# Four-deep gather buffers and row-index tiles for the routed-expert token fetch, with the fetch and index steps issued earlier

A Trainium2 kernel in raw Bass, reviewed for correctness before it was run.

## The reference

~~~python
import math
import jax, jax.numpy as jnp
from jax import lax
import numpy as np
D_MODEL = 1024
BATCH = 1
SEQ = 1024
DEPTH = 1
N_MIXERS = 2
N_LAYERS_A = (DEPTH + N_MIXERS - 1) // N_MIXERS
N_LAYERS_B = DEPTH // N_MIXERS
N_META = 16
D_RNN = D_MODEL
N_LRU_BLOCKS = 4
LRU_BLOCK = D_RNN // N_LRU_BLOCKS
CONV_WIDTH = 4
LRU_C = 8.0
HEAD_DIM = 64
N_Q_HEADS = D_MODEL // HEAD_DIM
N_KV_HEADS = 4
Q_PER_KV = N_Q_HEADS // N_KV_HEADS
WINDOW = 128
QKV_WIDTH = (N_Q_HEADS + 2 * N_KV_HEADS) * HEAD_DIM
N_BUCKETS = 32
MAX_EXACT = N_BUCKETS // 2
MAX_DISTANCE = WINDOW
N_EXPERTS = 64
TOP_K = 8
N_GROUPS = 8
TOPK_GROUPS = 4
D_EXPERT = 256
D_SHARED = 256
ROUTED_SCALE = 2.5
EXPERT_BLOCK = 256
ALPHA = (2 * DEPTH) ** 0.25
BETA = (8 * DEPTH) ** -0.25
LN_EPS = 1e-5
kernel_name = "hybrid_rglru_swa_sink_moe_deepnorm"
def _layer_norm(z, g, b):
    zf = z.astype(jnp.float32)
    mu = jnp.mean(zf, axis=-1, keepdims=True)
    var = jnp.mean(jnp.square(zf - mu), axis=-1, keepdims=True)
    out = (zf - mu) * lax.rsqrt(var + LN_EPS) * g.astype(jnp.float32) + b.astype(jnp.float32)
    return out.astype(z.dtype)
def _linear_combine(c1, c2):
    a1, b1 = c1
    a2, b2 = c2
    return a1 * a2, a2 * b1 + b2
def _rglru_mixer(h, w_in, b_in, conv_w, conv_b, w_gates, b_gates, a_param, w_out):
    B, L, _ = h.shape
    u = h @ w_in + b_in
    y = jax.nn.gelu(u[..., :D_RNN], approximate=True)
    xr = u[..., D_RNN:]
    xp = jnp.pad(xr, ((0, 0), (CONV_WIDTH - 1, 0), (0, 0)))
    xc = conv_b + xp[:, 0:L] * conv_w[0]
    for k in range(1, CONV_WIDTH):
        xc = xc + xp[:, k:k + L] * conv_w[k]
    g = jnp.einsum('blnc,ncd->blnd', xc.reshape(B, L, N_LRU_BLOCKS, LRU_BLOCK), w_gates) + b_gates
    gate_x = jax.nn.sigmoid(g[..., :LRU_BLOCK].astype(jnp.float32)).reshape(B, L, D_RNN)
    gate_a = jax.nn.sigmoid(g[..., LRU_BLOCK:].astype(jnp.float32)).reshape(B, L, D_RNN)
    log_a = -LRU_C * gate_a * jax.nn.softplus(-a_param.astype(jnp.float32))
    a = jnp.exp(log_a)
    mult = jnp.sqrt(-jnp.expm1(2.0 * log_a))
    bx = xc.astype(jnp.float32) * gate_x * mult
    _, hs = lax.associative_scan(_linear_combine, (a, bx), axis=1)
    return (y * hs.astype(h.dtype)) @ w_out
def _t5_bucket(d):
    d = jnp.maximum(d, 0)
    df = jnp.maximum(d, 1).astype(jnp.float32)
    large = MAX_EXACT + (jnp.log(df / MAX_EXACT) / math.log(MAX_DISTANCE / MAX_EXACT)
                         * (N_BUCKETS - MAX_EXACT)).astype(jnp.int32)
    large = jnp.minimum(large, N_BUCKETS - 1)
    return jnp.where(d < MAX_EXACT, d, large)
def _rel_bias(rel_table, d):
    b = rel_table[_t5_bucket(d)]
    return jnp.moveaxis(b, -1, 0).reshape(N_KV_HEADS, Q_PER_KV, *d.shape).astype(jnp.float32)
def _sink_attend(s, mask, sinks_hg, v):
    s = jnp.where(mask, s, -jnp.inf)
    sink = sinks_hg[None, :, :, None, None]
    m = jnp.maximum(jnp.max(s, axis=-1, keepdims=True), sink)
    p = jnp.exp(s - m)
    denom = jnp.sum(p, axis=-1, keepdims=True) + jnp.exp(sink - m)
    return jnp.einsum('bhgqk,bkhd->bqhgd', (p / denom).astype(v.dtype), v)
def _swa_mixer(h, w_qkv, sinks, w_o, rel_table):
    B, L, _ = h.shape
    n_blocks = (L - N_META) // WINDOW
    qkv = h @ w_qkv
    q = (qkv[..., :N_Q_HEADS * HEAD_DIM] * HEAD_DIM ** -0.5).reshape(B, L, N_KV_HEADS, Q_PER_KV, HEAD_DIM)
    k = qkv[..., N_Q_HEADS * HEAD_DIM:(N_Q_HEADS + N_KV_HEADS) * HEAD_DIM].reshape(B, L, N_KV_HEADS, HEAD_DIM)
    v = qkv[..., (N_Q_HEADS + N_KV_HEADS) * HEAD_DIM:].reshape(B, L, N_KV_HEADS, HEAD_DIM)
    sinks_hg = sinks.astype(jnp.float32).reshape(N_KV_HEADS, Q_PER_KV)
    qm, km, vm = q[:, :N_META], k[:, :N_META], v[:, :N_META]
    d_mm = jnp.arange(N_META)[:, None] - jnp.arange(N_META)[None, :]
    s_mm = jnp.einsum('bqhgd,bkhd->bhgqk', qm, km).astype(jnp.float32) + _rel_bias(rel_table, d_mm)
    o_meta = _sink_attend(s_mm, d_mm >= 0, sinks_hg, vm)
    def to_blocks(t):
        return jnp.moveaxis(t[:, N_META:].reshape(B, n_blocks, WINDOW, *t.shape[2:]), 1, 0)
    qb, kb, vb = to_blocks(q), to_blocks(k), to_blocks(v)
    kp = jnp.concatenate([jnp.zeros_like(kb[:1]), kb[:-1]], axis=0)
    vp = jnp.concatenate([jnp.zeros_like(vb[:1]), vb[:-1]], axis=0)
    qi = jnp.arange(WINDOW)[:, None]
    kj = jnp.arange(2 * WINDOW)[None, :]
    d_loc = WINDOW + qi - kj
    in_win = (d_loc >= 0) & (d_loc < WINDOW)
    in_cur = kj >= WINDOW
    m_idx = jnp.arange(N_META)[None, :]
    meta_vis = jnp.ones((WINDOW, N_META), dtype=bool)
    def block(args):
        n, q_n, kp_n, kc_n, vp_n, vc_n = args
        keys = jnp.concatenate([km, kp_n, kc_n], axis=1)
        vals = jnp.concatenate([vm, vp_n, vc_n], axis=1)
        d = jnp.concatenate([N_META + n * WINDOW + qi - m_idx, d_loc], axis=1)
        mask = jnp.concatenate([meta_vis, in_win & ((n > 0) | in_cur)], axis=1)
        s = jnp.einsum('bqhgd,bkhd->bhgqk', q_n, keys).astype(jnp.float32) + _rel_bias(rel_table, d)
        return _sink_attend(s, mask, sinks_hg, vals)
    o_blk = lax.map(block, (jnp.arange(n_blocks), qb, kp, kb, vp, vb))
    o_real = jnp.moveaxis(o_blk, 0, 1).reshape(B, L - N_META, N_Q_HEADS * HEAD_DIM)
    o = jnp.concatenate([o_meta.reshape(B, N_META, N_Q_HEADS * HEAD_DIM), o_real], axis=1)
    return o @ w_o
def _swiglu(x, w_gu, w_down):
    f = w_down.shape[0]
    gu = x @ w_gu
    return (jax.nn.silu(gu[..., :f]) * gu[..., f:]) @ w_down
def _route(xt, router_w, router_bias):
    n = xt.shape[0]
    scores = jax.nn.sigmoid(xt.astype(jnp.float32) @ router_w.astype(jnp.float32))
    choice = scores + router_bias.astype(jnp.float32)
    grp = choice.reshape(n, N_GROUPS, N_EXPERTS // N_GROUPS)
    grp_score = jnp.sum(lax.top_k(grp, 2)[0], axis=-1)
    _, gidx = lax.top_k(grp_score, TOPK_GROUPS)
    gmask = jnp.any(gidx[..., :, None] == jnp.arange(N_GROUPS), axis=-2)
    emask = jnp.repeat(gmask, N_EXPERTS // N_GROUPS, axis=-1)
    _, idx = lax.top_k(jnp.where(emask, choice, -jnp.inf), TOP_K)
    w = jnp.take_along_axis(scores, idx, axis=-1)
    w = w / (jnp.sum(w, axis=-1, keepdims=True) + 1e-20) * ROUTED_SCALE
    return idx, w
def _routed_experts(xt, idx, wts, w_gu, w_down):
    n, d = xt.shape
    n_assign = n * TOP_K
    flat_e = idx.reshape(-1)
    flat_tok = jnp.arange(n_assign, dtype=jnp.int32) // TOP_K
    flat_w = wts.reshape(-1)
    order = jnp.argsort(flat_e)
    sorted_e = flat_e[order]
    counts = jnp.bincount(flat_e, length=N_EXPERTS)
    padded = (counts + EXPERT_BLOCK - 1) // EXPERT_BLOCK * EXPERT_BLOCK
    start = jnp.cumsum(counts) - counts
    pend = jnp.cumsum(padded)
    pstart = pend - padded
    dest = pstart[sorted_e] + (jnp.arange(n_assign) - start[sorted_e])
    n_blocks = (n_assign + N_EXPERTS * (EXPERT_BLOCK - 1) + EXPERT_BLOCK - 1) // EXPERT_BLOCK
    rows_total = n_blocks * EXPERT_BLOCK
    row_tok = jnp.full((rows_total,), n, dtype=jnp.int32).at[dest].set(flat_tok[order])
    row_w = jnp.zeros((rows_total,), wts.dtype).at[dest].set(flat_w[order])
    block_e = jnp.minimum(jnp.searchsorted(pend, jnp.arange(n_blocks) * EXPERT_BLOCK, side='right'),
                          N_EXPERTS - 1)
    x_pad = jnp.concatenate([xt, jnp.zeros((1, d), xt.dtype)], axis=0)
    f = w_down.shape[1]
    def body(b, acc):
        rows = lax.dynamic_slice(row_tok, (b * EXPERT_BLOCK,), (EXPERT_BLOCK,))
        rw = lax.dynamic_slice(row_w, (b * EXPERT_BLOCK,), (EXPERT_BLOCK,))
        e = block_e[b]
        gu = x_pad[rows] @ w_gu[e]
        y = ((jax.nn.silu(gu[:, :f]) * gu[:, f:]) @ w_down[e]) * rw[:, None]
        return acc.at[rows].add(y)
    acc = lax.fori_loop(0, n_blocks, body, jnp.zeros((n + 1, d), xt.dtype))
    return acc[:n]
def _moe(h, router_w, router_bias, w_gu, w_down, sh_w_gu, sh_w_down):
    B, L, D = h.shape
    xt = h.reshape(B * L, D)
    idx, w = _route(xt, router_w, router_bias)
    routed = _routed_experts(xt, idx, w.astype(xt.dtype), w_gu, w_down)
    shared = _swiglu(xt, sh_w_gu, sh_w_down)
    return (routed + shared).reshape(B, L, D)
def setup_inputs(seed: int = 0) -> dict:
    key = jax.random.key(seed)
    ks = jax.random.split(key, 24)
    f32 = jnp.float32
    nrm = lambda k, s, sc: jax.random.normal(k, s, f32) * sc
    u = jax.random.uniform(ks[8], (N_LAYERS_A, D_RNN), f32, minval=0.9, maxval=0.999)
    s8 = u ** (1.0 / LRU_C)
    a_param = jnp.log(s8) - jnp.log1p(-s8)
    return {
        "x": nrm(ks[0], (BATCH, SEQ, D_MODEL), 1.0),
        "meta_tokens": nrm(ks[1], (N_META, D_MODEL), 1.0),
        "rg_w_in": nrm(ks[2], (N_LAYERS_A, D_MODEL, 2 * D_RNN), D_MODEL ** -0.5),
        "rg_b_in": nrm(ks[3], (N_LAYERS_A, 2 * D_RNN), 0.01),
        "rg_conv_w": nrm(ks[4], (N_LAYERS_A, CONV_WIDTH, D_RNN), CONV_WIDTH ** -0.5),
        "rg_conv_b": nrm(ks[5], (N_LAYERS_A, D_RNN), 0.01),
        "rg_w_gates": nrm(ks[6], (N_LAYERS_A, N_LRU_BLOCKS, LRU_BLOCK, 2 * LRU_BLOCK), LRU_BLOCK ** -0.5),
        "rg_b_gates": nrm(ks[7], (N_LAYERS_A, N_LRU_BLOCKS, 2 * LRU_BLOCK), 0.01),
        "rg_a_param": a_param,
        "rg_w_out": nrm(ks[9], (N_LAYERS_A, D_RNN, D_MODEL), D_RNN ** -0.5 * BETA),
        "attn_w_qkv": nrm(ks[10], (N_LAYERS_B, D_MODEL, QKV_WIDTH), D_MODEL ** -0.5),
        "attn_sinks": nrm(ks[11], (N_LAYERS_B, N_Q_HEADS), 1.0),
        "attn_w_o": nrm(ks[12], (N_LAYERS_B, N_Q_HEADS * HEAD_DIM, D_MODEL), (N_Q_HEADS * HEAD_DIM) ** -0.5 * BETA),
        "rel_bias_table": nrm(ks[13], (N_BUCKETS, N_Q_HEADS), 0.5),
        "ln_gain": 1.0 + nrm(ks[14], (DEPTH, 2, D_MODEL), 0.02),
        "ln_bias": nrm(ks[15], (DEPTH, 2, D_MODEL), 0.02),
        "router_w": nrm(ks[16], (DEPTH, D_MODEL, N_EXPERTS), D_MODEL ** -0.5),
        "router_bias": nrm(ks[17], (DEPTH, N_EXPERTS), 0.01),
        "expert_w_gu": nrm(ks[18], (DEPTH, N_EXPERTS, D_MODEL, 2 * D_EXPERT), D_MODEL ** -0.5),
        "expert_w_down": nrm(ks[19], (DEPTH, N_EXPERTS, D_EXPERT, D_MODEL), D_EXPERT ** -0.5 * BETA),
        "shared_w_gu": nrm(ks[20], (DEPTH, D_MODEL, 2 * D_SHARED), D_MODEL ** -0.5),
        "shared_w_down": nrm(ks[21], (DEPTH, D_SHARED, D_MODEL), D_SHARED ** -0.5 * BETA),
    }
def reference(x, meta_tokens, rg_w_in, rg_b_in, rg_conv_w, rg_conv_b, rg_w_gates, rg_b_gates,
              rg_a_param, rg_w_out, attn_w_qkv, attn_sinks, attn_w_o, rel_bias_table, ln_gain,
              ln_bias, router_w, router_bias, expert_w_gu, expert_w_down, shared_w_gu, shared_w_down):
    B = x.shape[0]
    meta = jnp.broadcast_to(meta_tokens[None].astype(x.dtype), (B, N_META, D_MODEL))
    h = jnp.concatenate([meta, x], axis=1)
    for i in range(DEPTH):
        j = i // N_MIXERS
        if i % N_MIXERS == 0:
            mix = _rglru_mixer(h, rg_w_in[j], rg_b_in[j], rg_conv_w[j], rg_conv_b[j],
                               rg_w_gates[j], rg_b_gates[j], rg_a_param[j], rg_w_out[j])
        else:
            mix = _swa_mixer(h, attn_w_qkv[j], attn_sinks[j], attn_w_o[j], rel_bias_table)
        h = _layer_norm(ALPHA * h + mix, ln_gain[i, 0], ln_bias[i, 0])
        ffn = _moe(h, router_w[i], router_bias[i], expert_w_gu[i], expert_w_down[i],
                   shared_w_gu[i], shared_w_down[i])
        h = _layer_norm(ALPHA * h + ffn, ln_gain[i, 1], ln_bias[i, 1])
    return h[:, N_META:]
_drawn_inputs = setup_inputs
def setup_inputs(seed=0):
    import zlib
    import numpy as np
    out = dict(_drawn_inputs(seed))
    spreads = {}
    factors = {'rg_b_gates': 16.76}
    for name, (base, spread) in spreads.items():
        noise = np.random.default_rng([zlib.crc32(name.encode()), seed]).standard_normal(out[name].shape)
        drawn = base * np.exp(spread * noise) if base else spread * noise
        out[name] = __import__('jax').numpy.asarray(drawn.astype(out[name].dtype))
    for name, factor in factors.items():
        out[name] = (out[name] * factor).astype(out[name].dtype)
    return out
~~~

## The kernel before

This version passed the check below.

Parts that the change does not touch are left out, as marked.

~~~python
import concourse.bass as bass
import numpy as np
from concourse import mybir
from concourse.alu_op_type import AluOpType as ALU
ACT = mybir.ActivationFunctionType
AX = mybir.AxisListType.X
F32 = mybir.dt.float32
F32R = mybir.dt.float32r
BF16 = mybir.dt.bfloat16
I32 = mybir.dt.int32
U32 = mybir.dt.uint32
P = 128
D = 1024
KT = D // P
N_META = 16
SEQ = 1024
L = N_META + SEQ
CHUNK = 348
LP = 3 * CHUNK
TILES = SEQ // P
LRU_BLOCKS = 4
LB = D // LRU_BLOCKS
LT = LB // P
CONV = 4
LRU_C = 8.0
AHEAD = 2
E = 64
TOP_K = 8
GROUPS = 8
GSIZE = E // GROUPS
TOP_GROUPS = 4
F = 256
FT = F // P
ROUTED_SCALE = 2.5
ALPHA = 2.0 ** 0.25
LN_EPS = 1e-5
LN_EPS2 = LN_EPS / ALPHA ** 2
BIG = 3e38
SQ = 32
NQ = P // SQ
QD = D // NQ
REST = (32, 0)
BLOCK = tuple(P + r for r in REST)
GB = tuple(-(-n // SQ) for n in BLOCK)
LO = SQ
assert max(REST) <= LO
SLOTS = 36
MORE_MAX = -(-(SEQ - P) // P)
COLS = E + 1
LINE = COLS * SLOTS
FIRST = GB[0] * COLS
LIST = SQ * LINE
LIST_COLS = LIST // P
assert LIST % P == 0 and P == 4 * SQ and GB[1] == NQ
assert GB[0] + MORE_MAX * NQ <= SLOTS and GB[0] * SQ == BLOCK[0] and GB[1] * SQ == BLOCK[1]
HALF = E // 2
BUFS = 4
T_MAX = 2 * (HALF + SEQ * TOP_K // P) + 2
assert T_MAX <= 2 * P and E % BUFS == 0
UPS = 2 * FT
DOWNS = tuple(4 if r else 2 for r in REST)
YS = tuple(3 if r else 1 for r in REST)
STORES = tuple(2 if r else 1 for r in REST)
HALF_SEQ = SEQ // 2
assert FT == 2 and HALF_SEQ == 512
C_BIN, C_CW, C_CB, C_BG, C_AP = 0, 16, 48, 56, 72
C_N = 80
# ... lines 68 to 80 left out
def split_product(pe, out, lhs, rhs, first, last):
    pe.matmul(out, lhs[0], rhs[0], start=first, stop=False)
    pe.matmul(out, lhs[0], rhs[1], start=False, stop=False)
    return pe.matmul(out, lhs[1], rhs[0], start=False, stop=last)
def build(nc, hT, h_rows, w_in, chan, w_gates, w_out, ln, router_w, router_b, w_gu, w_down,
          sh_gu, sh_down, out):
    m = SbufMap(nc)
    sem = lambda name: nc.alloc_semaphore(name)
    bank = nc.alloc_psum_tensor("bank", [P, 8, 512], F32)
    h1_rows = nc.dram_tensor("h1_rows", (SEQ, D), F32).ap()
    h1_quarters = h1_rows.rearrange("t (q f) -> (t q) f", q=NQ)
    expert_list = nc.dram_tensor("expert_list", (LIST, 2), F32).ap()
    routed_rows = nc.dram_tensor("routed_rows", (SEQ, D), F32).ap()
    sched_dram = nc.dram_tensor("sched_dram", (P, 4), I32).ap()
# ... lines 95 to 97 left out
    ones = m.at("ones", o + 768, [P, P], BF16)
    iota_e_i = m.at("iota_e_i", o + 1024, [P, E], I32)
    iota_e = m.at("iota_e", o + 1280, [P, E], F32)
    quarter = m.at("quarter", o + 1536, [P, 1], F32)
    entry_i = m.at("entry_i", o + 1696, [P, TILES], I32)
    rank_i = m.at("rank_i", o + 1760, [P, 2, TOP_K], I32)
    rank_f = m.at("rank_f", o + 1824, [P, 2, TOP_K], F32)
    pick = m.at("pick", o + 1600, [P, 2, 6], F32)
    block_id = m.at("block_id", o + 2112, [P, 1], F32)
    block_id_i = m.at("block_id_i", o + 2144, [P, 1], I32)
    lane_i = m.at("lane_i", o + 2464, [P, 1], I32)
    lane = m.at("lane", o + 2496, [P, 1], F32)
    of_pair = m.at("of_pair", o + 2528, [P, 4], F32)
    extra, eps = of_pair[:, 0:1], of_pair[:, 1:2]
    nmean = m.at("nmean", o + 2560, [P, 2], F32)
    sum_sq = m.at("sum_sq", o + 2592, [P, 1], F32)
    place = m.at("place", o + 2176, [P, TILES, TOP_K], I32)
    eps2 = m.at("eps2", o + 2624, [P, 1], F32)
    norm2 = [m.at(f"norm2_{j}", o + 2656 + 32 * j, [P, 5], F32) for j in range(2)]
    mean2, var2 = [a[:, 0:2] for a in norm2], [a[:, 2:5] for a in norm2]
    rbias = m.at("rbias", o + 2752, [P, E], F32)
    sched_row = m.at("sched_row", o + 3008, [1, 4 * P], I32)
    par = m.at("par", o + 5056, [P, C_N], F32)
    lru_coef = m.at("lru_coef", o + 5376, [P, 2, KT], F32)
    sp_tmp = m.at("sp_tmp", o + 5440, [P, 4, KT], F32)
    stats = m.at("stats", o + 5568, [P, 2, 6], F32)
    mv = m.at("mv", o + 5632, [P, 2], F32)
    rstd = m.at("rstd", o + 5664, [P, 2], F32)
    mask = m.at("mask", o + 5696, [P, E], BF16)
    cum = m.at("cum", o + 5824, [P, 2, E], BF16)
    entry = m.at("entry", 212192, [P, TILES, TOP_K, 2], F32)
    picks = m.at("picks", o + 5056, [P, 2, 2, 6], F32)
    of_row = [m.at(f"of_row{j}", o + 5184 + 32 * j, [P, 2, 2], F32) for j in range(2)]
    to_row = [m.at(f"to_row{j}", o + 5248 + 32 * j, [P, 2], I32) for j in range(2)]
    from_row = [m.at(f"from_row{j}", o + 5312 + 32 * j, [P, 6], I32) for j in range(2)]
    hT_raw = m.at("hT_raw", 0, [P, KT, LP], F32)
    hT_lo = m.at("hT_lo", 0, [P, KT, LP], F32R)
    hT_hi = m.at("hT_hi", 33408, [P, KT, LP], F32R)
    NW = 3
    win_raw = [m.at(f"win_raw{j}", 66816 + 8192 * j, [P, KT, P], F32) for j in range(NW)]
    win_lo = [m.at(f"win_lo{j}", 66816 + 8192 * j, [P, KT, P], F32R) for j in range(NW)]
    win_hi = [m.at(f"win_hi{j}", 66816 + 8192 * j + 4096, [P, KT, P], F32R) for j in range(NW)]
    wg_raw = m.at("wg_raw", 91392, [P, LT, 2 * LB], F32)
    wg_lo = m.at("wg_lo", 91392, [P, LT, 2 * LB], F32R)
    wg_hi = m.at("wg_hi", 91392 + 4096, [P, LT, 2 * LB], F32R)
    zT = m.at("zT", 99584, [P, KT, SEQ], F32)
    xr = m.at("xr", 132992, [P, LT, LP + CONV - 1], F32)
    xc = m.at("xc", 141376, [P, LT, LP], F32)
    xc_hi = m.at("xc_hi", 149728, [P, LT, LP], F32R)
    xc_lo = m.at("xc_lo", 158080, [P, LT, LP], F32R)
    gate_x = m.at("gate_x", 166432, [P, LT, LP], F32)
    gate_a = m.at("gate_a", 174784, [P, LT, LP], F32)
    decay = m.at("decay", 183136, [P, LT, LP], F32)
    th = m.at("th", 191488, [P, LT, LP], F32)
    pads = m.at("pads", 191488, [P, LIST_COLS, 2], F32)
    pads_i = m.at("pads_i", 196768, [P, LIST_COLS], I32)
    wout_raw = m.at("wout_raw", 0, [P, KT, D], F32)
    wout_lo = m.at("wout_lo", 0, [P, KT, D], F32R)
# ... lines 156 to 169 left out
    expert = m.at("expert", 212160, [P, TOP_K], F32)
    h1T = m.at("h1T", 132992, [P, KT, SEQ], F32)
    h1 = m.at("h1", 166432, [P, TILES, D], F32)
    wgu_at = (0, 16384, 166432, 182816)
    wgu = [m.at(f"wgu{j}", wgu_at[j], [P, FT, KT, 2 * P], F32) for j in range(BUFS)]
    wd_at, wd_hi_at = (32768, 132992), (40960, 141184)
    wd_raw = [m.at(f"wd_raw{j}", wd_at[j], [P, FT, D], F32) for j in range(2)]
    wd_lo = [m.at(f"wd_lo{j}", wd_at[j], [P, FT, D], F32R) for j in range(2)]
    wd_hi = [m.at(f"wd_hi{j}", wd_hi_at[j], [P, FT, D], F32R) for j in range(2)]
    sg = m.at("sg", 49152, [P, FT, SEQ], F32)
    y_rest = m.at("y_rest", 49152, [P, 2, 512], F32)
    sh = m.at("sh", 57504, [P, FT, SEQ], F32)
    lists = m.at("lists", 66816, [P, LINE, 2], F32)
    xT = [m.at(f"xT{j}", 85536 + 6144 * j, [P, KT, SQ * GB[j]], F32) for j in range(2)]
    hid_hi = [m.at(f"hid_hi{j}", (129152, 96416)[j], [P, FT, 2 * P], F32R) for j in range(2)]
    hid_lo = [m.at(f"hid_lo{j}", (131200, 98464)[j], [P, FT, P], F32R) for j in range(2)]
    sgu = m.at("sgu", 99584, [P, KT, 2 * F], F32)
    ln_f = m.at("ln_f", 99584, [P, 2, D], F32)
    sdn = m.at("sdn", 107776, [P, FT, D], F32)
    xg = [m.at(f"xg{j}", 115968 + (0, 1024 * GB[0])[j], [P, GB[j], QD], F32) for j in range(2)]
    cnt = m.at("cnt", 126208, [P, 6, E], F32)
    gact = m.at("gact", 126208, [P, FT, BLOCK[0]], F32)
    sched = m.at("sched", 127744, [P, 8], F32)
    sched_i = m.at("sched_i", 127776, [P, 6], I32)
    ranked = m.at("ranked", 127808, [P, 5, E], F32)
    ranked_i = m.at("ranked_i", 127808, [P, 5, E], I32)
    hid = m.at("hid", 127808, [P, FT, BLOCK[0]], F32)
    ysb = [m.at(f"ysb{j}", 149376 + 8192 * j, [P, 2, D], F32) for j in range(2)]
    routed = m.at("routed", 0, [P, TILES, D], F32)
    consts_ready = sem("consts_ready")
    places_ready, pads_ready = sem("places_ready"), sem("pads_ready")
    list_cleared = sem("list_cleared")
    y_stored = [sem(f"y_stored{j}") for j in range(2)]
    par_loaded = sem("par_loaded")
    hT_loaded = [sem(f"hT_loaded{k}") for k in range(KT)]
    hT_hi_ready, hT_lo_ready = sem("hT_hi_ready"), sem("hT_lo_ready")
    win_loaded = [sem(f"win_loaded{j}") for j in range(NW)]
    win_hi_ready, win_lo_ready = sem("win_hi_ready"), sem("win_lo_ready")
# ... lines 208 to 247 left out
    N_IN = 2 * LT * LRU_BLOCKS
    PER = 4 * LT
# ... lines 250 to 282 left out
    def mixer_pool(pool):
# ... lines 284 to 310 left out
        s.step(pool.memset(pick[:, :, :], 0.0))
        for q in range(NQ):
            s.step(pool.memset(pick[q * SQ:(q + 1) * SQ, 0, q:q + 1], 1.0))
            g = NQ + q % (LO // SQ)
            s.step(pool.memset(pick[q * SQ:(q + 1) * SQ, 1, g:g + 1], 1.0))
            s.step(pool.memset(quarter[q * SQ:(q + 1) * SQ, :], float(q)))
        s.step(pool.iota(entry_i[:, :], pattern=[[P, TILES]], base=0, channel_multiplier=1))
# ... lines 318 to 453 left out
    def mixer_dve(dve):
# ... lines 455 to 461 left out
        dve.tensor_scalar(lane_i[:, :], block_id_i[:, :], 2, 3, ALU.logical_shift_right,
                          ALU.logical_shift_left)
        s.step(dve.tensor_scalar(pads_i[:, :], pads_i[:, :], 7, None, ALU.bitwise_and))
        s.step(dve.tensor_copy(lane[:, :], lane_i[:, :]))
        s.step(dve.tensor_scalar(extra, block_id[:, :], -float(HALF), None, ALU.add))
        dve.tensor_scalar(pads[:, :, 0], pads_i[:, :], lane[:, 0:1], float(SEQ), ALU.add,
                          ALU.add).then_inc(pads_ready, 1)
        a, e, r, q2 = par[:, C_AP:C_AP + KT], sp_tmp[:, 0, :], sp_tmp[:, 1, :], sp_tmp[:, 2, :]
        v = sp_tmp[:, 3, :]
        dve.wait_ge(act_step, 2)
        dve.wait_ge(par_loaded, 16)
        s.step(dve.tensor_scalar(r, e, 2.0, None, ALU.add))
        s.step(dve.reciprocal(r, r))
        s.step(dve.tensor_tensor(r, e, r, ALU.mult))
        s.step(dve.tensor_tensor(q2, r, r, ALU.mult))
        s.step(dve.tensor_scalar(v, q2, 1.0 / 19, 1.0 / 17, ALU.mult, ALU.add))
        for d in (15, 13, 11, 9, 7, 5, 3, 1):
            s.step(dve.tensor_tensor(v, v, q2, ALU.mult))
            s.step(dve.tensor_scalar(v, v, 1.0 / d, None, ALU.add))
        s.step(dve.scalar_tensor_tensor(v, v, 2.0, r, ALU.mult, ALU.mult))
        s.step(dve.tensor_scalar(r, a, -1.0, 0.0, ALU.mult, ALU.max))
        s.step(dve.tensor_tensor(v, v, r, ALU.add))
        s.step(dve.tensor_scalar(lru_coef[:, 0, :], v, -LRU_C, None, ALU.mult))
        dve.tensor_scalar(lru_coef[:, 1, :], v, LRU_C, None, ALU.mult).then_inc(coef_ready, 1)
        for n in range(LRU_BLOCKS):
            for c in range(LT):
# ... lines 488 to 523 left out
    scores_read = sem("scores_read")
    turned, h1T_moved = sem("turned"), sem("h1T_moved")
    logits_ready, scores_ready = sem("logits_ready"), sem("scores_ready")
    mask_ready, rank_ready, rank_read = sem("mask_ready"), sem("rank_ready"), sem("rank_read")
# ... lines 528 to 533 left out
    first_ready = sem("first_ready")
    sh_up, sh_act, sh_ready = sem("sh_up"), sem("sh_act"), sem("sh_ready")
    hid_clear = sem("hid_clear")
    up_done, down_done = sem("up_done"), sem("down_done")
    from_ready, of_step, of_ready = sem("from_ready"), sem("of_step"), sem("of_ready")
    xg_clear, xT_ready = sem("xg_clear"), sem("xT_ready")
    silu_ready, hid_ready, hid_step = sem("silu_ready"), sem("hid_ready"), sem("hid_step")
    y_act, y_dve, ysb_free = sem("y_act"), sem("y_dve"), sem("ysb_free")
    halves = lambda a: a.rearrange("p (c t) -> p c t", c=2)
    def before(counts, i, j):
        return i * (sum(counts) // 2) + j // 2 * sum(counts) + j % 2 * counts[0]
    def stores_to(i, j):
        return loads(i, j) * STORES[j % 2] + 16 * (j % 2)
    def wgu_loads(i, j):
        return i * 16 // BUFS + j // BUFS * 16 + 16
    def loads(i, j):
        return i * 8 + j // 2 * 16 + 16
    wgu_loaded = [sem(f"wgu_loaded{j}") for j in range(BUFS)]
    wd_loaded = [sem(f"wd_loaded{j}") for j in range(2)]
    lists_loaded, lists_rest_loaded = sem("lists_loaded"), sem("lists_rest_loaded")
    gathered = [sem(f"gathered{j}") for j in range(2)]
    wd_hi_ready, wd_lo_ready = sem("wd_hi_ready"), sem("wd_lo_ready")
    lnf_loaded, sdn_loaded = sem("lnf_loaded"), sem("sdn_loaded")
    y_rest_ready = sem("y_rest_ready")
    routed_ready = [sem(f"routed_ready{i}") for i in range(TILES)]
    sh_down_done, sh_read = sem("sh_down_done"), sem("sh_read")
    mean2_ready, sum2_ready, std2_ready = sem("mean2_ready"), sem("sum2_ready"), sem("std2_ready")
    out_ready, out_stored = sem("out_ready"), sem("out_stored")
    stores_done = sem("stores_done")
    BY_BANK = 4
    def shared_down(pe, n):
        for c in range(2):
            for k in range(FT):
                mm = pe.matmul(bank[:, 2 * (n % BY_BANK) + c, :], sh[:, k, cols(n)],
                               sdn[:, k, c * 512:(c + 1) * 512],
                               start=(k == 0), stop=(k == FT - 1))
        mm.then_inc(sh_down_done, 1)
    sp_pass, pool_pass, pe_pass = sem("sp_pass"), sem("pool_pass"), sem("pe_pass")
    dve_pass = sem("dve_pass")
    def blocks_to_run(eng):
        return eng.value_load(sched_i[0:1, 4:5], min_val=E, max_val=T_MAX)
    def of_block(eng, t, what, top):
        return eng.value_load(sched_row[0:1, bass.ds(t * 2 + what, 1)], min_val=0, max_val=top)
    def groups_of(eng, t, b):
        at = of_block(eng, t, 0, (SLOTS - GB[b]) * COLS + E)
        return lists[:, bass.ds(at, GB[b], COLS), :]
    def steps(eng):
        n = eng.value_load(sched_i[0:1, 5:6], min_val=E - BUFS, max_val=T_MAX - BUFS)
        with eng.Fori(0, n, BUFS) as i:
            for j in range(BUFS):
                yield i, j, 4
        for j in range(BUFS):
            yield n, j, BUFS - 1 - j
    def experts_sp(sp):
        for i in range(TILES):
# ... lines 589 to 613 left out
        def load_wgu(i, j):
            e = of_block(sp, i + j, 1, E - 1)
            sp.dma_start(wgu[j % BUFS][:, :, :, :].rearrange("p f k c -> p (f k c)"),
                         w_gu[bass.ds(e, 1)].rearrange("o p f k c -> p (o f k c)")
                         ).then_inc(wgu_loaded[j % BUFS], 16)
        def load_wd(i, j):
            e = of_block(sp, i + j, 1, E - 1)
            sp.dma_start(wd_raw[j % 2][:, :, :],
                         w_down[bass.ds(e, 1)].rearrange("o p k c -> p (o k) c")
                         ).then_inc(wd_loaded[j % 2], 16)
        load_wgu(0, 0)
        sp.wait_ge(lists_loaded, 16 * NQ)
        load_wd(0, 0)
        load_wgu(0, 1)
        sp.wait_ge(h1_stored, 16 * TILES)
        sp.wait_ge(routed_begun, 16 * TILES)
        sp.wait_ge(turned, TILES)
        load_wgu(0, 2)
        sp.wait_ge(sh_up, 2 * FT)
        sp.dma_start(sdn[:, :, :], sh_down.rearrange("(k p) c -> p k c", p=P)
                     ).then_inc(sdn_loaded, 16)
        for q in range(NQ):
            sp.dma_start(lists[q * SQ:(q + 1) * SQ, FIRST:, :],
                         expert_list.rearrange("(a c) w -> a c w", a=SQ)[:, FIRST:, :]
                         ).then_inc(lists_rest_loaded, 16)
        load_wgu(0, 3)
        sp.dma_start(ln_f[:, :, :], ln[2:4, :].unsqueeze(0).to_broadcast([P, 2, D])
                     ).then_inc(lnf_loaded, 16)
        sp.wait_ge(sched_loaded, 16)
        for i, j, more in steps(sp):
            if more >= 4:
                sp.wait_ge(up_done, (i + j) * UPS + 2 * UPS)
                sp.sem_inc(sp_pass, 1)
                load_wgu(i, j + 4)
            if more >= 1:
                sp.wait_ge(down_done, DOWNS[1] + before(DOWNS, i, j))
                sp.sem_inc(sp_pass, 1)
                load_wd(i, j + 1)
    def experts_pool(pool):
# ... lines 653 to 655 left out
        def enlist(i):
            pool.wait_ge(place_ready, i + 1)
            for j in range(TOP_K):
                pool.indirect_dma_start(
                    out=expert_list,
                    out_offset=bass.IndirectOffsetOnAxis(ap=place[:, i, j:j + 1], axis=0),
                    in_=entry[:, i, j, :], in_offset=None).then_inc(listed, 16)
        for i in range(TILES - 2):
            enlist(i)
        pool.wait_ge(z_lo_ready, TILES - AHEAD)
        pool.wait_ge(norm_ready, TILES)
        for b in range(2):
            pool.memset(hid_hi[b][:, :, :].bitcast(F32), 0.0).then_inc(hid_clear, 1)
            pool.memset(hid_lo[b][:, :, :].bitcast(F32), 0.0).then_inc(hid_clear, 1)
            pool.memset(xg[b][:, :, :], 0.0).then_inc(xg_clear, 1)
        for i in range(TILES - 2, TILES):
            enlist(i)
        pool_n[0] = s.n
        def fetch(i, j):
            b = j % 2
            pool.wait_ge(from_ready, i + j + 1)
            pool.sem_inc(pool_pass, 1)
            for g in range(GB[b]):
                pool.indirect_dma_start(
                    out=xg[b][:, g, :], out_offset=None, in_=h1_quarters,
                    in_offset=bass.IndirectOffsetOnAxis(ap=from_row[b][:, g:g + 1], axis=0),
                    bounds_check=NQ * SEQ - 1, oob_is_err=False).then_inc(gathered[b], 16)
        pool.wait_ge(routed_begun, 16 * TILES)
        pool.wait_ge(h1_stored, 16 * TILES)
        pool.wait_ge(xg_clear, 2)
        fetch(0, 0)
        fetch(0, 1)
        for j in range(2, 4):
            pool.wait_ge(xT_ready, j - 1)
            fetch(0, j)
        pool.wait_ge(sched_loaded, 16)
        for i, j, more in steps(pool):
            t, b = i + j, j % 2
            if more >= 4:
                pool.wait_ge(xT_ready, t + 3)
                pool.sem_inc(pool_pass, 1)
                fetch(i, j + 4)
            pool.wait_ge(y_stored[1 - b], stores_to(i, j - 1))
            pool.sem_inc(ysb_free, 1)
            pool.wait_ge(y_act, t + 2)
            pool.sem_inc(pool_pass, 1)
            pool.wait_ge(y_dve, YS[1] + before(YS, i, j + 1))
            pool.sem_inc(pool_pass, 1)
            for half, r in enumerate((P, REST[b])[0:STORES[b]]):
                pool.indirect_dma_start(
                    out=routed_rows,
                    out_offset=bass.IndirectOffsetOnAxis(ap=to_row[b][0:r, half:half + 1],
                                                         axis=0),
                    in_=ysb[b][0:r, half, :], in_offset=None,
                    bounds_check=SEQ - 1, oob_is_err=False, compute_op=ALU.add
                    ).then_inc(y_stored[b], 16)
    def experts_pe(pe):
        def mix(i, ks):
# ... lines 714 to 723 left out
        def turn(i):
# ... lines 725 to 729 left out
            for k in range(KT):
                mm = pe.transpose(bank[:, 4 + k // 4, (k % 4) * P:(k % 4 + 1) * P],
                                  h1[:, i, k * P:(k + 1) * P], ident[:, :])
            mm.then_inc(turned, 1)
        def logits(i):
            pe.wait_ge(h1T_moved, i + 1)
# ... lines 736 to 743 left out
        def rank(i):
            pe.wait_ge(mask_ready, i + 1)
            pe.matmul(bank[:, 6 + i % 2, E:2 * E], ones[:, :], cum[:, i % 2, :],
                      start=True, stop=False)
            pe.matmul(bank[:, 6 + i % 2, E:2 * E], tri[:, :], mask[:, :],
                      start=False, stop=True).then_inc(rank_ready, 1)
        def shared_up(f, half, c):
            if f and c == 0:
                pe.wait_ge((sh_act, sh_ready)[half], f)
            for k in range(KT):
                mm = pe.matmul(bank[:, 2 * half + c, :],
# ... lines 755 to 782 left out
        t = TILES - 1
        pe.matmul(bank[:, 6, 0:E], ones[:, :], cum[:, t % 2, :], start=True, stop=False)
        pe.matmul(bank[:, 6, 0:E], ones[:, :], mask[:, :], start=False, stop=True
                  ).then_inc(count_ready, 1)
        shared_up(0, 1, 1)
# ... lines 788 to 790 left out
        pe.wait_ge(sh_act, FT)
        pe.wait_ge(sh_ready, FT)
        pe.wait_ge(sched_ready, 1)
        def up(i, j):
            b = j % 2
            pe.wait_ge(xT_ready, i + j + 1)
            pe.sem_inc(pe_pass, 1)
            pe.wait_ge(wgu_loaded[j % BUFS], wgu_loads(i, j))
            pe.sem_inc(pe_pass, 1)
            for f in range(FT):
                pe.wait_ge(hid_ready, (i + j) * FT + f + 1)
                for half in range(2):
                    c = half * P
                    for k in range(KT):
                        mm = pe.matmul(bank[:, 2 * f + half, 0:BLOCK[b]],
                                       wgu[j % BUFS][:, f, k, c:c + P], xT[b][:, k, 0:BLOCK[b]],
                                       start=(k == 0), stop=(k == KT - 1))
                    mm.then_inc(up_done, 1)
# ... lines 809 to 849 left out
    def experts_act(act):
# ... lines 851 to 865 left out
        def move_turned(t):
            act.wait_ge(turned, t + 1)
            act.activation(h1T[:, :, cols(t)],
                           bank[:, 4:6, :].rearrange("p b (k t) -> p (b k) t", t=P),
# ... lines 870 to 916 left out
        for i, j, more in steps(act):
            t, b = i + j, j % 2
            act.wait_ge(wd_loaded[b], loads(i, j))
            for k in range(FT):
                act.activation(wd_hi[b][:, k, :], wd_raw[b][:, k, :], ACT.Copy
# ... lines 922 to 936 left out
    def experts_dve(dve):
# ... lines 938 to 964 left out
        def route(i):
# ... lines 966 to 982 left out
            s.step(dve.match_replace(choice[:, :], sm(5), choice[:, :], BIG))
            dve.tensor_scalar(mask[:, :], choice[:, :], BIG / 2, None, ALU.is_gt
                              ).then_inc(mask_ready, 1)
            s.step(dve.tensor_copy(expert[:, :], idx_u[:, 1, :]))
# ... lines 987 to 995 left out
            s.step(dve.tensor_reduce(sm(8)[:, 0:1], sm(7), AX, ALU.add))
            s.step(dve.tensor_scalar(sm(8)[:, 1:2], sm(8)[:, 0:1], 1e-20, None, ALU.add))
            s.step(dve.reciprocal(sm(8)[:, 2:3], sm(8)[:, 1:2]))
            s.step(dve.tensor_scalar(entry[:, i, :, 1].bitcast(F32), sm(7),
                                     sm(8)[:, 2:3], ROUTED_SCALE / ALPHA,
                                     ALU.mult, ALU.mult))
        def places(i):
# ... lines 1003 to 1013 left out
            s.step(dve.tensor_copy(low, small[:, 9, :]))
            s.step(dve.tensor_scalar(high, low, 5, None, ALU.logical_shift_right))
            s.step(dve.tensor_scalar(low, low, SQ - 1, None, ALU.bitwise_and))
            s.step(dve.scalar_tensor_tensor(rank_f[:, 0, :], low, float(LINE),
                                            expert[:, :], ALU.mult, ALU.add))
# ... lines 1019 to 1048 left out
        def gate_shared(f):
            dve.wait_ge(sh_act, f + 1)
            dve.wait_ge(sh_up, 2 * f + 2)
            dve.tensor_tensor(halves(sh[:, f, :]), halves(sg[:, f, :]), bank[:, 2:4, :],
                              ALU.mult).then_inc(sh_ready, 1)
        key, srt, expert_of, tokens, more, ends = (cnt[:, j, :] for j in range(6))
        code, low, one, done, part = (ranked[:, j, :] for j in range(5))
        code_i, low_i, more_i = ranked_i[:, 0, :], ranked_i[:, 1, :], ranked_i[:, 3, :]
# ... lines 1057 to 1061 left out
        for g in range(0, E, 8):
            s.step(dve.max(srt[:, g:g + 8], key))
            if g + 8 < E:
                s.step(dve.match_replace(key, srt[:, g:g + 8], key, -BIG))
        s.step(dve.tensor_scalar(code_i, srt, float(E - 1), None, ALU.add))
        s.step(dve.tensor_scalar(low_i, code_i, E - 1, None, ALU.bitwise_and))
        s.step(dve.tensor_scalar(expert_of, low_i, -1.0, float(E - 1), ALU.mult, ALU.add))
        dve.tensor_copy(sched_row[:, 0:4 * HALF].rearrange("o (p b w) -> o b p w", b=2, w=2),
                        expert_of[0:1, :].rearrange("o (b p) -> o b p", b=2).unsqueeze(3
                            ).to_broadcast([1, 2, HALF, 2])).then_inc(first_ready, 1)
        s.step(dve.tensor_scalar(low_i, code_i, 6, None, ALU.logical_shift_right))
        s.step(dve.tensor_scalar(more_i[:, 0:HALF], low_i[:, 0:HALF], 2 * P - 1 - BLOCK[0], None,
                                 ALU.add))
        s.step(dve.tensor_scalar(more_i[:, HALF:E], low_i[:, HALF:E], P - 1, None, ALU.add))
        s.step(dve.memset(one, 1.0))
        s.step(dve.tensor_scalar(more_i, more_i, 7, None, ALU.logical_shift_right))
        s.step(dve.tensor_scalar(more, more_i, -1.0, 0.0, ALU.add, ALU.max))
        s.step(dve.tensor_tensor_scan(ends, one, more, 0.0, ALU.mult, ALU.add))
        gate_shared(0)
        s.step(dve.tensor_scalar(sched_i[:, 4:5], ends[:, E - 1:E], 1.0, None, ALU.add))
        s.step(dve.tensor_scalar(sched_i[:, 4:5], sched_i[:, 4:5], 1, 2, ALU.logical_shift_right,
                                 ALU.logical_shift_left))
        s.step(dve.tensor_scalar(sched_i[:, 5:6], sched_i[:, 4:5], E - BUFS, None, ALU.add))
        s.step(dve.tensor_scalar(sched_i[:, 4:5], sched_i[:, 4:5], E, None, ALU.add))
        s.step(dve.tensor_scalar(done, ends, extra, None, ALU.is_le))
        s.step(dve.tensor_reduce(sc(4), done, AX, ALU.add))
        s.step(dve.tensor_tensor(part, more, done, ALU.mult))
        s.step(dve.tensor_reduce(sc(5), part, AX, ALU.add))
        s.step(dve.tensor_scalar(sc(5), extra, sc(5), float(NQ), ALU.subtract, ALU.mult))
        s.step(dve.tensor_scalar(sc(6), sc(4), HALF - 0.5, float(GB[0] - NQ), ALU.is_lt,
                                 ALU.mult))
        s.step(dve.tensor_scalar(sc(6), sc(6), sc(5), float(NQ), ALU.add, ALU.add))
        s.step(dve.tensor_scalar(done, iota_e[:, :], sc(4), None, ALU.is_equal))
        s.step(dve.tensor_tensor(part, done, expert_of, ALU.mult))
        s.step(dve.tensor_reduce(sc(3), part, AX, ALU.add))
        s.step(dve.tensor_scalar(sc(7), sc(4), E - 0.5, float(E), ALU.is_gt, ALU.mult))
        s.step(dve.tensor_tensor(sc(7), sc(7), sc(3), ALU.add))
        s.step(dve.scalar_tensor_tensor(sc(2), sc(6), float(COLS), sc(7), ALU.mult, ALU.add))
        s.step(dve.memset(sc(0), float(E)))
        s.step(dve.memset(sc(1), 0.0))
        s.step(dve.tensor_copy(sched_i[:, 0:4], sched[:, 0:4]))
        dve.sem_inc(sched_ready, 2)
        for done_sem, count in ((up_done, UPS), (down_done, DOWNS[1]),
                                (y_act, 1), (y_dve, YS[1]), (ysb_free, 1), (hid_ready, FT)):
            dve.sem_inc(done_sem, count)
        dve_steps.append(s.n)
        def rows_from(i, j):
            b = j % 2
            dve.tensor_scalar(from_row[b][:, 0:GB[b]], groups_of(dve, i + j, b)[:, :, 0],
                              float(NQ), quarter[:, 0:1], ALU.mult, ALU.add
                              ).then_inc(from_ready, 1)
        def rows_of(i, j):
            t, b = i + j, j % 2
            dve.tensor_tensor(
                picks[:, :, :, 0:GB[b]],
                groups_of(dve, t, b).rearrange("p g w -> p w g").unsqueeze(1
                    ).to_broadcast([P, 2, 2, GB[b]]),
                pick[:, :, 0:GB[b]].unsqueeze(2).to_broadcast([P, 2, 2, GB[b]]), ALU.mult
                ).then_inc(of_step, 1)
            dve.wait_ge(of_step, t * 2 + 1)
            dve.tensor_reduce(of_row[b][:, :, :], picks[:, :, :, 0:GB[b]], AX, ALU.add
                              ).then_inc(of_step, 1)
            dve.wait_ge(of_step, t * 2 + 2)
            dve.tensor_copy(to_row[b][:, :], of_row[b][:, :, 0]).then_inc(of_ready, 1)
        def turn(i, j):
            b = j % 2
            dve.wait_ge(gathered[b], loads(i, j) * GB[b])
            dve.transpose(xT[b][:, :, :].rearrange("p k (g a) -> p k g a", a=SQ),
                          xg[b][:, :, :].rearrange("p g (k c) -> p k g c", c=SQ)
                          ).then_inc(xT_ready, 1)
        def hidden(i, j, f):
            t, b = i + j, j % 2
            n = BLOCK[b]
            dve.wait_ge(silu_ready, t * FT + f + 1)
            dve.wait_ge(up_done, t * UPS + UPS + 2 * f + 2)
            up = bank[:, 2 * f + 1, 0:n]
            dve.tensor_tensor(hid[:, f, 0:n], gact[:, f, 0:n], up, ALU.mult
                              ).then_inc(hid_step, 1)
            dve.tensor_tensor(hid_hi[b][:, f, 0:n], gact[:, f, 0:n], up, ALU.mult
                              ).then_inc(hid_step, 1)
            dve.wait_ge(hid_step, t * 2 * FT + 2 * f + 2)
            low = dve.tensor_tensor(hid_lo[b][:, f, :], hid[:, f, 0:P],
                                    hid_hi[b][:, f, 0:P].bitcast(F32), ALU.subtract)
            if REST[b]:
                low = dve.tensor_tensor(hid_hi[b][:, f, P + LO:P + LO + REST[b]],
                                        hid[:, f, P:n], hid_hi[b][:, f, P:n].bitcast(F32),
                                        ALU.subtract)
            low.then_inc(hid_ready, 1)
        dve.wait_ge(h1_stored, 16 * TILES)
        dve.wait_ge(hid_clear, 4)
        dve.wait_ge(lists_loaded, 16 * NQ)
        dve.wait_ge(first_ready, 1)
        rows_from(0, 0)
        rows_from(0, 1)
        gate_shared(1)
        turn(0, 0)
        rows_from(0, 2)
        turn(0, 1)
        rows_from(0, 3)
        hidden(0, 0, 0)
        hidden(0, 0, 1)
        dve.wait_ge(lists_rest_loaded, 16 * NQ)
        dve.wait_ge(sched_loaded, 16)
        for i, j, more in steps(dve):
            t, b = i + j, j % 2
            for k in range(FT):
                dve.wait_ge(wd_hi_ready, t * FT + k + 1)
                dve.tensor_tensor(wd_lo[b][:, k, :], wd_raw[b][:, k, :],
                                  wd_hi[b][:, k, :].bitcast(F32), ALU.subtract
                                  ).then_inc(wd_lo_ready, 1)
            if more >= 2:
                dve.wait_ge(up_done, t * UPS + 2 * UPS)
                turn(i, j + 2)
            if more >= 4:
                rows_from(i, j + 4)
            if more:
                dve.wait_ge(down_done, DOWNS[1] + before(DOWNS, i, j))
                hidden(i, j + 1, 0)
                hidden(i, j + 1, 1)
            dve.wait_ge(ysb_free, t + 1)
            dve.sem_inc(dve_pass, 1)
            rows_of(i, j)
            dve.wait_ge(down_done, DOWNS[1] + before(DOWNS, i, j) + 2)
            dve.tensor_scalar(ysb[b][:, 0, 512:D], bank[:, 5, :], of_row[b][:, 0, 1:2],
                              None, ALU.mult).then_inc(y_dve, 1)
            for c in range(2 if REST[b] else 0):
                dve.wait_ge(y_rest_ready, before([2 * (r > 0) for r in REST], i, j) + c + 1)
                dve.scalar_tensor_tensor(
                    ysb[b][0:REST[b], 1, c * 512:(c + 1) * 512], bank[0:REST[b], 6 + c, :],
                    of_row[b][0:REST[b], 1, 1:2], y_rest[0:REST[b], c, :], ALU.mult, ALU.add
                    ).then_inc(y_dve, 1)
        dve_steps.append(s.n)
    def last_sp(sp):
# ... lines 1195 to 1220 left out
    def last_dve(dve):
        s = Chain(dve, dve_step)
        s.n = dve_steps[-1]
        def add_shared(n):
# ... lines 1225 to 1232 left out
            dve.wait_ge(sh_read, n + 1)
            dve.tensor_scalar(mean2[b][:, 1:2], mean2[b][:, 0:1], -1.0 / D, None, ALU.mult
                              ).then_inc(mean2_ready, 1)
        def finish(n):
# ... lines 1237 to 1275 left out
def kernel(x, meta_tokens, rg_w_in, rg_b_in, rg_conv_w, rg_conv_b, rg_w_gates, rg_b_gates,
# ... lines 1277 to 1280 left out
    from concourse.bass_utils import run_bass_kernel_spmd
    h = np.concatenate([np.asarray(meta_tokens), np.asarray(x)[0]], axis=0)
    per_channel = lambda a: np.asarray(a).reshape(-1, P).T
    arrays = {
# ... lines 1285 to 1287 left out
        "chan": np.concatenate([per_channel(a) for a in (rg_b_in, rg_conv_w, rg_conv_b,
                                                         rg_b_gates, rg_a_param)], axis=1),
        "w_gates": np.asarray(rg_w_gates)[0],
        "w_out": np.asarray(rg_w_out)[0],
# ... lines 1292 to 1294 left out
        "router_b": np.asarray(router_bias),
        "w_gu": np.asarray(expert_w_gu)[0].reshape(E, NQ, KT, SQ, 2, FT, P).transpose(
            0, 1, 3, 5, 2, 4, 6).reshape(E, P, FT, KT, 2 * P),
        "w_down": np.asarray(expert_w_down)[0].reshape(E, FT, P, D).transpose(0, 2, 1, 3),
# ... lines 1299 to 1303 left out
    args = [nc.dram_tensor(f"in_{k}", a.shape, F32, kind="ExternalInput").ap()
            for k, a in arrays.items()]
    out = nc.dram_tensor("out", (SEQ, D), F32, kind="ExternalOutput").ap()
# ... lines 1307 to 1310 left out
~~~

## The change

The change deepens prefetch of gathered token rows in the routed-expert loop. `xg`, `from_row` and `gathered` go from two copies to `BUFS` = 4, so Pool can fetch block t+4 once block t has been transposed, instead of after block t+2. DVE writes the first four index tiles up front and moves `rows_from(i, j + 4)` to the top of each trip. The two new data buffers reuse SBUF whose earlier contents are no longer needed, guarded by waits on `turned` and `sh_ready`.

~~~diff
--- before.py
+++ after.py
@@ -128,9 +128,9 @@
     entry = m.at("entry", 212192, [P, TILES, TOP_K, 2], F32)
     picks = m.at("picks", o + 5056, [P, 2, 2, 6], F32)
     of_row = [m.at(f"of_row{j}", o + 5184 + 32 * j, [P, 2, 2], F32) for j in range(2)]
     to_row = [m.at(f"to_row{j}", o + 5248 + 32 * j, [P, 2], I32) for j in range(2)]
-    from_row = [m.at(f"from_row{j}", o + 5312 + 32 * j, [P, 6], I32) for j in range(2)]
+    from_row = [m.at(f"from_row{j}", o + 5312 + 32 * j, [P, 6], I32) for j in range(BUFS)]
     hT_raw = m.at("hT_raw", 0, [P, KT, LP], F32)
     hT_lo = m.at("hT_lo", 0, [P, KT, LP], F32R)
     hT_hi = m.at("hT_hi", 33408, [P, KT, LP], F32R)
     NW = 3
@@ -185,9 +185,10 @@
     hid_lo = [m.at(f"hid_lo{j}", (131200, 98464)[j], [P, FT, P], F32R) for j in range(2)]
     sgu = m.at("sgu", 99584, [P, KT, 2 * F], F32)
     ln_f = m.at("ln_f", 99584, [P, 2, D], F32)
     sdn = m.at("sdn", 107776, [P, FT, D], F32)
-    xg = [m.at(f"xg{j}", 115968 + (0, 1024 * GB[0])[j], [P, GB[j], QD], F32) for j in range(2)]
+    xg_at = (115968, 115968 + 1024 * GB[0], 199200, 53248)
+    xg = [m.at(f"xg{j}", xg_at[j], [P, GB[j % 2], QD], F32) for j in range(BUFS)]
     cnt = m.at("cnt", 126208, [P, 6, E], F32)
     gact = m.at("gact", 126208, [P, FT, BLOCK[0]], F32)
     sched = m.at("sched", 127744, [P, 8], F32)
     sched_i = m.at("sched_i", 127776, [P, 6], I32)
@@ -550,9 +551,9 @@
         return i * 8 + j // 2 * 16 + 16
     wgu_loaded = [sem(f"wgu_loaded{j}") for j in range(BUFS)]
     wd_loaded = [sem(f"wd_loaded{j}") for j in range(2)]
     lists_loaded, lists_rest_loaded = sem("lists_loaded"), sem("lists_rest_loaded")
-    gathered = [sem(f"gathered{j}") for j in range(2)]
+    gathered = [sem(f"gathered{j}") for j in range(BUFS)]
     wd_hi_ready, wd_lo_ready = sem("wd_hi_ready"), sem("wd_lo_ready")
     lnf_loaded, sdn_loaded = sem("lnf_loaded"), sem("sdn_loaded")
     y_rest_ready = sem("y_rest_ready")
     routed_ready = [sem(f"routed_ready{i}") for i in range(TILES)]
@@ -671,29 +672,30 @@
         for i in range(TILES - 2, TILES):
             enlist(i)
         pool_n[0] = s.n
         def fetch(i, j):
-            b = j % 2
+            b, x = j % 2, j % BUFS
             pool.wait_ge(from_ready, i + j + 1)
             pool.sem_inc(pool_pass, 1)
             for g in range(GB[b]):
                 pool.indirect_dma_start(
-                    out=xg[b][:, g, :], out_offset=None, in_=h1_quarters,
-                    in_offset=bass.IndirectOffsetOnAxis(ap=from_row[b][:, g:g + 1], axis=0),
-                    bounds_check=NQ * SEQ - 1, oob_is_err=False).then_inc(gathered[b], 16)
+                    out=xg[x][:, g, :], out_offset=None, in_=h1_quarters,
+                    in_offset=bass.IndirectOffsetOnAxis(ap=from_row[x][:, g:g + 1], axis=0),
+                    bounds_check=NQ * SEQ - 1, oob_is_err=False).then_inc(gathered[x], 16)
         pool.wait_ge(routed_begun, 16 * TILES)
         pool.wait_ge(h1_stored, 16 * TILES)
         pool.wait_ge(xg_clear, 2)
         fetch(0, 0)
         fetch(0, 1)
-        for j in range(2, 4):
-            pool.wait_ge(xT_ready, j - 1)
-            fetch(0, j)
+        pool.wait_ge(turned, TILES)
+        fetch(0, 2)
+        pool.wait_ge(sh_ready, FT)
+        fetch(0, 3)
         pool.wait_ge(sched_loaded, 16)
         for i, j, more in steps(pool):
             t, b = i + j, j % 2
             if more >= 4:
-                pool.wait_ge(xT_ready, t + 3)
+                pool.wait_ge(xT_ready, t + 1)
                 pool.sem_inc(pool_pass, 1)
                 fetch(i, j + 4)
             pool.wait_ge(y_stored[1 - b], stores_to(i, j - 1))
             pool.sem_inc(ysb_free, 1)
@@ -1106,9 +1108,9 @@
             dve.sem_inc(done_sem, count)
         dve_steps.append(s.n)
         def rows_from(i, j):
             b = j % 2
-            dve.tensor_scalar(from_row[b][:, 0:GB[b]], groups_of(dve, i + j, b)[:, :, 0],
+            dve.tensor_scalar(from_row[j % BUFS][:, 0:GB[b]], groups_of(dve, i + j, b)[:, :, 0],
                               float(NQ), quarter[:, 0:1], ALU.mult, ALU.add
                               ).then_inc(from_ready, 1)
         def rows_of(i, j):
             t, b = i + j, j % 2
@@ -1124,11 +1126,11 @@
             dve.wait_ge(of_step, t * 2 + 2)
             dve.tensor_copy(to_row[b][:, :], of_row[b][:, :, 0]).then_inc(of_ready, 1)
         def turn(i, j):
             b = j % 2
-            dve.wait_ge(gathered[b], loads(i, j) * GB[b])
+            dve.wait_ge(gathered[j % BUFS], wgu_loads(i, j) * GB[b])
             dve.transpose(xT[b][:, :, :].rearrange("p k (g a) -> p k g a", a=SQ),
-                          xg[b][:, :, :].rearrange("p g (k c) -> p k g c", c=SQ)
+                          xg[j % BUFS][:, :, :].rearrange("p g (k c) -> p k g c", c=SQ)
                           ).then_inc(xT_ready, 1)
         def hidden(i, j, f):
             t, b = i + j, j % 2
             n = BLOCK[b]
@@ -1152,29 +1154,29 @@
         dve.wait_ge(lists_loaded, 16 * NQ)
         dve.wait_ge(first_ready, 1)
         rows_from(0, 0)
         rows_from(0, 1)
+        rows_from(0, 2)
+        rows_from(0, 3)
         gate_shared(1)
         turn(0, 0)
-        rows_from(0, 2)
         turn(0, 1)
-        rows_from(0, 3)
         hidden(0, 0, 0)
         hidden(0, 0, 1)
         dve.wait_ge(lists_rest_loaded, 16 * NQ)
         dve.wait_ge(sched_loaded, 16)
         for i, j, more in steps(dve):
             t, b = i + j, j % 2
+            if more >= 4:
+                rows_from(i, j + 4)
             for k in range(FT):
                 dve.wait_ge(wd_hi_ready, t * FT + k + 1)
                 dve.tensor_tensor(wd_lo[b][:, k, :], wd_raw[b][:, k, :],
                                   wd_hi[b][:, k, :].bitcast(F32), ALU.subtract
                                   ).then_inc(wd_lo_ready, 1)
             if more >= 2:
                 dve.wait_ge(up_done, t * UPS + 2 * UPS)
                 turn(i, j + 2)
-            if more >= 4:
-                rows_from(i, j + 4)
             if more:
                 dve.wait_ge(down_done, DOWNS[1] + before(DOWNS, i, j))
                 hidden(i, j + 1, 0)
                 hidden(i, j + 1, 1)
~~~

## The check

The check is the build for the chip, then a run in the instruction-level simulator with its race detector on. The run must end, and the outputs must be finite and agree with the reference within bounds. The ways it can end:

A. it passes
B. a data race: two accesses to the same memory (SBUF, PSUM or DRAM) that nothing orders, a PSUM bank conflict among them
C. a semaphore race: a wait that different increments can meet, or an increment or clear that is not ordered with a wait and can change what the wait sees
D. deadlock or hang: instructions wait on each other for ever, whether the build finds the cycle, the simulator stops, or the run times out
E. NaN or inf turns up in an output or on the way
F. wrong values: finite, but they differ from the reference by more than the check allows
G. a read of memory that was never written or still holds another tile's data, or an access out of bounds
H. the build refuses the kernel: no space, an operand or instruction that the hardware rules do not allow, or a check of the builder such as low-precision accumulation
I. the chip stops the program with an error

## The review, before the run

**Sizes.** `GB` = (5, 4) and `QD` = 256, so even buffers take 5120 bytes and odd ones 4096.
- `xg0` is 115968–121088 and `xg1` is 121088–125184, both unchanged.
- `xg3` is 53248–57344. That is exactly `sg[:, 1, :]`. It starts where `y_rest` ends (49152 + 4096) and stops before `sh` at 57504.
- `xg2` is 199200–204320. It starts where `h1` and `wgu3` end (182816 + 16384).
- `from_row2` and `from_row3` land at o+5376 and o+5408, on `lru_coef`, which only the mixer uses. They end before `sp_tmp` at o+5440.

**`xg3` against `sg`.** ACT writes `sg[:, 1, :]` and `gate_shared(1)` reads it. Pool waits `sh_ready` ≥ FT = 2 before `fetch(0, 3)`, and each `gate_shared` adds one. Ordered.

**`gathered` counts.** Block t adds 16·GB to `gathered[t % 4]`. The wait is `wgu_loads(i, j) * GB[b]` = (4i + 16·(j//4) + 16)·GB, which is 16·GB·(t//4 + 1). This also holds for `turn(i, j + 2)` with j+2 = 4 or 5. Block t+4 is fetched only after `xT_ready` ≥ t+1, so its increments cannot satisfy block t's wait.

**`xg` reuse.** `fetch(t+4)` overwrites the buffer that `turn(t)` read. `pool.wait_ge(xT_ready, t + 1)` is exactly that transpose. Safe.

**`from_row` reuse.** `rows_from(t+4)` at the top of trip t overwrites the tile read by `fetch(t)`. DVE already passed the full `gathered` wait for block t inside `turn(t)`, in the prologue for blocks 0 and 1 and in trip t−2 after that. Moving it earlier is safe only because the tile is now four deep, and it is.

**`from_ready`.** The prologue gives 4 and trip t raises it to t+5. `fetch(t+4)` waits t+5.

**Deadlock.** DVE trip t needs the gather of t+2, issued in Pool trip t−2. That trip needs `xT_ready` t−1 and `from_ready` t+3, both produced by DVE by trip t−2. `ysb_free` t+1 comes from Pool trip t−1, whose fetch needs only DVE work from trip t−1 or before. In the prologue Pool waits for `gate_shared(1)`, and DVE reaches that before waiting on any gather. No cycle. The four tail trips issue no fetch and no index step, as before.

**Early index reads.** `rows_from(0, 2)` and `(0, 3)` read the first-pass list columns and the schedule entries covered by `lists_loaded` and `first_ready`. Neither needs `lists_rest_loaded`.

**Least trust: `xg2`.** The value of `o` and several buffers after `wout_lo` are not shown, so two questions stay open.
- Overlap: `quarter`, `pick` and `sched_row` stay live in the loop, so o must be at least 202784 for them to clear 204320. `pool.wait_ge(turned, TILES)` is what an overlay on `ident` would need, since PE's transposes are its visible readers. Routing users are also finished before `from_ready` 3, which follows `lists_loaded`. If o were 199840, right after `th`, this would be a race on the schedule row.
- Initial contents: the clearing loop is still `for b in range(2)`, so `xg2` and `xg3` are never zeroed. Pad indices exceed `NQ * SEQ - 1` and leave their rows untouched. `xg3` then holds finite `sg` values. Block 2 belongs to the second-largest expert, probably near 160 rows, so stale bytes would likely show only in group 4, 203296–204320. If those were never written, NaN would pass through pad columns, though pad rows are not stored. Finite leftovers are harmless because matmul columns are independent tokens.

**Numerics, PSUM, stores.** The same values are gathered, and the matmul and scatter code is unchanged. `xT[b]` reuse still waits on `up_done`.

The explicit guards suggest the overlay was matched to dead, finite data, but the shown lines do not prove it.

Chances: A 66%, B 11%, C 2%, D 3%, E 8%, F 3%, G 5%, H 2%, I 0%.

Forecast: A

## The result

The version produced NaN or inf.

~~~text
NonfiniteError: xg2_162 has 672 nan elements, 0.41015625%
~~~

## The repair

A later version passed the same check. Against the failing version:

~~~diff
--- before.py
+++ after.py
@@ -677,22 +677,24 @@
             pool.wait_ge(from_ready, i + j + 1)
             pool.sem_inc(pool_pass, 1)
             for g in range(GB[b]):
                 pool.indirect_dma_start(
                     out=xg[x][:, g, :], out_offset=None, in_=h1_quarters,
                     in_offset=bass.IndirectOffsetOnAxis(ap=from_row[x][:, g:g + 1], axis=0),
                     bounds_check=NQ * SEQ - 1, oob_is_err=False).then_inc(gathered[x], 16)
         pool.wait_ge(routed_begun, 16 * TILES)
         pool.wait_ge(h1_stored, 16 * TILES)
-        pool.wait_ge(xg_clear, 2)
+        pool.wait_ge(turned, TILES)
+        pool.wait_ge(count_ready, 1)
+        pool.memset(xg[2][:, :, :], 0.0).then_inc(xg_clear, 1)
+        pool.wait_ge(xg_clear, 3)
         fetch(0, 0)
         fetch(0, 1)
-        pool.wait_ge(turned, TILES)
         fetch(0, 2)
         pool.wait_ge(sh_ready, FT)
         fetch(0, 3)
         pool.wait_ge(sched_loaded, 16)
         for i, j, more in steps(pool):
             t, b = i + j, j % 2
             if more >= 4:
                 pool.wait_ge(xT_ready, t + 1)
                 pool.sem_inc(pool_pass, 1)
~~~

## Why

**The fault.** The change adds two gather buffers, but the loop that clears them still covers two: `for b in range(2):` with `pool.memset(xg[b][:, :, :], 0.0).then_inc(xg_clear, 1)`. Pool then passes `pool.wait_ge(xg_clear, 2)`. No clear shown covers `xg[2]` or `xg[3]` before their first gather.

**Why a gather does not fill a buffer.** Pad entries of the list get a token number of at least 1024 from `pads_i[:, :], lane[:, 0:1], float(SEQ)`. `rows_from` multiplies it by `float(NQ)` and adds `quarter`, so the row index is at least 4096. The gather has `bounds_check=NQ * SEQ - 1, oob_is_err=False`, a limit of 4095, so a pad's row is skipped and its bytes in `xg` stay as they were. In the earlier version those bytes were zeros or a token row from an earlier block. In `xg2` they are whatever that SBUF held before.

**The message.** `xg2` is 128 × 5 × 256 = 163840 elements, and 672 of them is 0.41015625%, as printed. A list lane is loaded into all four quarters, so one pad leaves four partition rows of 256 elements untouched in a group. 672 = 4 × 168 fits that. It is not a multiple of 256, so the NaN lies in only part of the skipped rows and the rest held leftovers that were not NaN. The simulator fills memory that was never written with NaN, so holes among the tensors that used 199200–204320 before are the likely source. In `turn`, `dve.transpose` reads the whole of `xg[j % BUFS]`, pad rows included.

**The repair.** The cure is `pool.memset(xg[2][:, :, :], 0.0).then_inc(xg_clear, 1)`. `pool.wait_ge(xg_clear, 3)` then holds the gathers until all three clears have finished, so the memset cannot race a gather into the same bytes. This removes the uninitialised contents and does not merely quiet the check.

The memset cannot join the earlier loop if the bytes are still in use there. The new position waits `turned` ≥ TILES, the last transposes by PE, and `count_ready` ≥ 1, the last matmul with `ones` in the shown code. In the failing version `fetch(0, 2)` had `from_ready` 3 inside it as well. The memset comes before that wait, so it needs its own. Moving the `turned` wait ahead of `fetch(0, 0)` follows from this and has no other part in the cure.

`xg3` is not cleared in the repair either, and that version passes. It lies exactly on `sg[:, 1, :]`, which ACT has filled by the time `sh_ready` reaches FT.

**Not settled.** The evidence does not show which old tensors and gaps lie under `xg2`, how many pads there were, or which instruction raised the error. A leftover integer pattern that reads as a float NaN cannot be excluded, though the cause and the cure would be the same.

## On a chip

Probably little harm, not run: by the shown code a pad is one column of `xT` and later one row of `ysb`, and the scatter drops it, since its row index of at least 1024 is above `bounds_check=SEQ - 1`. The pad rows would hold whatever SBUF contained and should not reach a real token. This rests on the code shown; no skill page gives the first contents of SBUF.

## The review in hindsight

The review found the cause and then forecast A. It wrote that "the clearing loop is still `for b in range(2)`, so `xg2` and `xg3` are never zeroed", that pads leave rows untouched, and that never-written bytes would pass NaN on.

The step that went wrong is "The explicit guards suggest the overlay was matched to dead, finite data". A wait on `turned` orders accesses; it says nothing about whether every byte underneath was ever written. For `xg3` the review proved the overlay was one fully written tensor. For `xg2` it had no such proof and still gave NaN only 8%.

The shown code tilted the other way. `th`, the one shown mixer tensor reaching into the range, ends at 199840, so the other 4480 of 5120 bytes rested on other tensors leaving no hole. The old `xg_clear` memsets, together with `oob_is_err=False`, showed that the kernel relied on cleared buffers. The remark that pad rows are not stored concerns the final output, while the check also rejects NaN on the way.

Its counts, reuse orders and deadlock analysis agree with the repair, which left those lines alone.

## What to carry to other kernels

When a buffer array is made longer, look for every loop that prepares it, such as a clear over `range(2)`, and compare its bound with the new length. A gather that skips out-of-range rows does not write its whole destination, so that destination needs defined contents first. A wait that proves the old tenant is dead does not prove that the old tenants covered every byte. If the new clear overlays live data, make it wait for the last accesses to that data and order it before the first gather, as the repair does.
